# A change to a kernel

A Trainium2 kernel in raw Bass. Each change is traced through the code before it is run; then its result is given, and at the end why.

## The inputs

From the reference program:

~~~python
D_MODEL = 1024
BATCH = 1
SEQ = 512
DEPTH = 2
HEAD_DIM = 64
BLOCK = 128
A_Q_HEADS = 8
A_KV_HEADS = 2
A_WINDOW = 128
B_Q_HEADS = 8
B_KV_HEADS = 2
CMP_LEN = 32
CMP_STRIDE = 16
CMP_HIDDEN = 128
SLC_LEN = 64
N_SLC = 16
N_LOCAL_SLC = 2
B_WINDOW = 512
D_FF = 2816
CONV_WIDTH = 3
ROPE_THETA = 10000.0
EPS = 1e-6
TINY = 1e-30
A_WIDTH = A_Q_HEADS * HEAD_DIM
A_KV_WIDTH = A_KV_HEADS * HEAD_DIM
B_WIDTH = B_Q_HEADS * HEAD_DIM
B_KV_WIDTH = B_KV_HEADS * HEAD_DIM
N_NSA_GATES = 3 * B_Q_HEADS
IN_SIZES = (A_WIDTH, A_KV_WIDTH, A_KV_WIDTH,
            B_WIDTH, B_KV_WIDTH, B_KV_WIDTH, B_KV_WIDTH, B_KV_WIDTH, B_KV_WIDTH, B_KV_WIDTH,
            N_NSA_GATES, D_MODEL, D_MODEL)
IN_COLS = sum(IN_SIZES)
N_A_LAYERS = DEPTH // 2
N_B_LAYERS = DEPTH - N_A_LAYERS
DN_HEADS = 8
DN_HEAD_DIM = D_MODEL // DN_HEADS
DN_WIDTH = DN_HEADS * DN_HEAD_DIM
CONV_K = 4
DN_CHUNK = 64
DA_HEADS = 8
DA_HEAD_DIM = D_MODEL // (2 * DA_HEADS)
DA_V_DIM = 2 * DA_HEAD_DIM
Q_BLOCK = 128
def setup_inputs(seed=0):
    out = dict(first_inputs(seed))
    for name, value in second_inputs(seed + 1).items():
        if name != "x":
            out[name + "_2"] = value
    return out
def setup_inputs(seed=0):
    import zlib
    import numpy as np
    out = dict(_drawn_inputs(seed))
    spreads = {}
    factors = {'cmp_b1': 3.075,
     'ffn_conv_b': 3.242,
     'a_norm_w_2': 6.255,
     'b_lambda_2': 7.12,
     'b_subln_w_2': 6.424}
    for name, (base, spread) in spreads.items():
        noise = np.random.default_rng([zlib.crc32(name.encode()), seed]).standard_normal(out[name].shape)
        drawn = base * np.exp(spread * noise) if base else spread * noise
        out[name] = __import__('jax').numpy.asarray(drawn.astype(out[name].dtype))
    for name, factor in factors.items():
        out[name] = (out[name] * factor).astype(out[name].dtype)
    return out
~~~

## The kernel

This version passes the check below. Parts that the changes do not touch are left out, as marked.

~~~python
from contextlib import ExitStack, contextmanager
import math
import numpy as np
import concourse.bass as bass
from concourse import mybir
F32 = mybir.dt.float32
I32 = mybir.dt.int32
U32 = mybir.dt.uint32
F32R = mybir.dt.float32r
ALU = mybir.AluOpType
ACT = mybir.ActivationFunctionType
AX = mybir.AxisListType.X
P = 128
T = 512
NT = T // P
D = 1024
KD = D // P
LAYERS = 2
# ... lines 19 to 21 left out
FF = 2816
PAIRS = FF // P
# ... lines 24 to 28 left out
ALPHA = (2 * LAYERS) ** 0.25
SCALE = HD ** -0.5
# ... lines 31 to 69 left out
class Sequence:
# ... lines 71 to 79 left out
    def step(self, mark=None, ch=None, inc=1):
        ch = ch or self.chief
        self.n[ch] = self.n.get(ch, 0) + inc
        if mark:
            self.new.marks[self.tag + mark] = {ch: (self.n[ch], [name for name, _ in self.loops])}
        return inc
    def note(self, mark):
        self.new.marks[self.tag + mark] = {ch: (n, [name for name, _ in self.loops])
                                for ch, n in self.n.items() if not ch.startswith("dma")}
# ... lines 89 to 105 left out
    def at(self, mark, of=None, back=None, first=False):
        counts = self.old.marks.get(self.tag + mark) or self.old.marks.get(mark)
        if counts is None:
            return 1
        ch = of or next(iter(counts))
        n, loops = counts[ch]
        return self.value(ch, n, [] if first else loops, back)
    def so_far(self, ch=None):
        ch = ch or self.chief
        return self.value(ch, self.n[ch], [name for name, _ in self.loops])
# ... lines 116 to 142 left out
def build(nc, ins, out, old, new):
    ctx = ExitStack()
    with ctx:
# ... lines 146 to 149 left out
        pe_done, act_done, dve_done, pool_done = (semaphore(n) for n in ("pe_done", "act_done", "dve_done", "pool_done"))
# ... lines 151 to 167 left out
        psum = ctx.enter_context(nc.psum_tensor("psum", [P, 8, 512], F32))
# ... lines 169 to 171 left out
        ident, ones, perm = cc("ident"), cc("ones"), cc("perm")
# ... lines 173 to 216 left out
        sq = sigb
# ... lines 218 to 224 left out
        gate = take(NT, 24)
# ... lines 226 to 291 left out
        eg_b, rs2, total2 = tg_b[0], K0_b, M_b[0]
# ... lines 293 to 318 left out
        total3 = pda[:, 0]
# ... lines 320 to 360 left out
        CHAIN = [(j, kind, qt, [k for k in (qt - 1, qt) if k >= 0] if kind == "A" else list(range(qt + 1)))
                 for j in range(4) for qt in range(NT) for kind in ("A", "cmp", "slc", "win")]
        NP = len(CHAIN)
# ... lines 364 to 385 left out
        def _(sp):
# ... lines 387 to 403 left out
            def used(turn, r):
                sp.wait_ge(slot_used, turn * R + (r + 1))
# ... lines 406 to 439 left out
            sp.wait_ge(dve_done, seq.at("L0.down.g"))
# ... lines 441 to 443 left out
            sp.wait_ge(dve_done, seq.at("L1.n4.t7"))
# ... lines 445 to 451 left out
            for k in range(KD):
                sp.wait_ge(act_done, seq.at(f"m1.x{k}"))
# ... lines 454 to 512 left out
            def at(table):
                return bass.IndirectOffsetOnAxis(ap=table, axis=0)
# ... lines 515 to 565 left out
        def _(pe):
# ... lines 567 to 655 left out
            def sums_in_parts(stage, acc, src, apart, bank=7):
                for n, k in enumerate(apart[:-1]):
                    pe.wait_ge(act_done, seq.at(f"{stage}.sq{k}"))
                    pe.matmul(psum[:, bank, :], ones, src[:, k, :], start=(n == 0), stop=False)
                pe.wait_ge(dve_done, seq.at(f"{stage}.acc"))
                pe.matmul(psum[:, bank, :], ones, acc, start=(len(apart) == 1), stop=False)
                pe.wait_ge(act_done, seq.at(f"{stage}.sq{apart[-1]}"))
                pe.matmul(psum[:, bank, :], ones, src[:, apart[-1], :], start=False, stop=True) \
                    .then_inc(pe_done, seq.step(f"{stage}.ss"))
            def added_sums(stage, acc, bank=7, done="ss", pre="acc"):
                pe.wait_ge(dve_done, seq.at(f"{stage}.{pre}"))
                pe.matmul(psum[:, bank, :], ones, acc, start=True, stop=True) \
                    .then_inc(pe_done, seq.step(f"{stage}.{done}"))
            def column_sums(stage, src, bank=7, pre="sq", done="ss", written=act_done, order=range(KD)):
# ... lines 670 to 672 left out
                mm.then_inc(pe_done, seq.step(f"{stage}.{done}"))
# ... lines 674 to 676 left out
            for l in range(LAYERS):
              with seq.layer(l):
# ... lines 679 to 721 left out
                def gate_step(i):
                    n, k = i // KD, i % KD
                    if k == 0:
                        pe.wait_ge(act_done, seq.at(f"gates.d{n - 1}" if n else "tm.e3"))
                        gate_weights[:] = [v.rearrange("p (k c) -> p k c", c=P) for v in weights()]
                    mm = product(psum[:, 7, :], [v[:, k, :] for v in gate_weights], [v[:, k, :] for v in both],
                                 k == 0, k == KD - 1)
                    if k == KD - 1:
                        mm.then_inc(slot_used, seq.step(f"gates.t{n}", ch="slot"))
                def scores(p):
                    j, kind, qt, kts = CHAIN[p]
                    if p >= 2:
                        pe.wait_ge(act_done, seq.at(f"h{p - 2}.e"))
                    else:
                        pe.wait_ge(dve_done, seq.at(f"rope{len(TURNS) - 1}"))
                        pe.wait_ge(act_done, seq.at("cmp.out"))
                    for g in range(2):
                        rows = slice(HD * g, HD * g + HD)
                        q = {"A": fm[rows, QA + j], "cmp": fm[rows, QB + j]}.get(kind, turned_q[rows, j])
                        keys = kcp[rows, g, :] if kind == "cmp" else \
                            keys_r[rows, KEYS[kind], kts[0] * P:(kts[-1] + 1) * P]
                        pe.matmul(psum[:, 2 * (p % 2) + g, 0:width(p)], q[:, qt * P:(qt + 1) * P], keys,
                                  start=True, stop=True).then_inc(pe_done, seq.step(f"h{p}.S"))
                def turn(p):
                    _, kind, qt, kts = CHAIN[p]
                    pe.wait_ge(dve_done, seq.at(f"h{p}.p"))
                    pe.wait_ge(act_done, seq.at(f"h{p - 1}.t" if p else "tm.e1"))
                    for g in range(2):
                        src = pbuf[:, 2 * (p % 2) + g, :]
                        if kind == "cmp":
                            mm = pe.transpose(psum[0:NC, 4 + g, 0:P], src[:, 0:NC], ident)
                        else:
                            for i in range(len(kts)):
                                c = slice(i * P, (i + 1) * P)
                                mm = pe.transpose(psum[:, 4 + g, c], src[:, c], ident)
                    mm.then_inc(pe_done, seq.step(f"h{p}.T"))
                def weigh(p):
                    j, kind, qt, kts = CHAIN[p]
                    cols_out = slice(0, P) if kind == "A" else slice(P, 2 * P)
                    first, last = kind in ("A", "cmp"), kind in ("A", "win")
                    pe.wait_ge(act_done, seq.at(f"h{p}.t"))
                    if kind == "A":
                        pe.wait_ge(act_done, seq.at(f"out{p // 4 - 1}" if p else "tm.e2"))
                    n = 1 if kind == "cmp" else len(kts)
                    for i in range(n):
                        for g in range(2):
                            dims = slice(HD * g, HD * g + HD)
                            u, acc = 2 * (p % 2) + g, psum[dims, 6, cols_out]
                            if kind == "cmp":
                                mm = pe.matmul(acc, vcp[0:NC, g, dims], ptbuf[0:NC, u, 0:P], start=True, stop=False)
                            else:
                                mm = pe.matmul(acc, values[:, KEYS[kind], kts[i], dims], ptbuf[:, u, i * P:(i + 1) * P],
                                               start=first and i == 0, stop=last and i == n - 1)
                            if i == n - 1:
# ... lines 776 to 790 stand in the diff
                        pe.wait_ge(dve_done, seq.at(f"branch.d{r - 2}"))
                    w = [v.rearrange("p (k c) -> p k c", c=P) for v in weights()]
                    for n in LAST_PAIR_LAST:
# ... lines 794 to 806 left out
                scaled_tile("up", 4, lambda: added_sums("n3", total))
                for r in range(5, 2 * PAIRS):
                    scaled_tile("up", r)
                for k in range(PAIRS):
                    w = [v.rearrange("p (k c) -> p k c", c=P) for v in weights()]
                    pe.wait_ge(dve_done, seq.at(f"down.lo{k}"))
                    for c in ((4, 5, 6, 7, 0, 1, 2, 3) if k == 0 else (7, 0, 1, 2, 3, 4, 5, 6)):
                        if k == 0 and c == 0:
                            pe.wait_ge(dve_done, seq.at(f"up.d{2 * PAIRS - 1}"))
                        mm = product(psum[:, c, :], [v[:, c, :] for v in w], [g_high(k), g_r[:, k, :]],
                                     k == 0, k == PAIRS - 1)
# ... lines 818 to 823 stand in the diff
                    for _ in range(PAD):
                        pe.matmul(psum[:, 7, 0:2], ident, slot()[:, 0:2], start=True, stop=True) \
                            .then_inc(slot_used, seq.step(ch="slot"))
# ... lines 827 to 833 stand in the diff
                    idle_products(5, 5)
            z_weights = []
            z_free = {24: (act_done, "dn.d20"), 25: (act_done, "dn.d21"), 26: (act_done, "dn.d24"),
                      27: (act_done, "nq14.ln"), 28: (dve_done, "d7.M0"), 29: (act_done, "d7.Ts6"),
                      30: (dve_done, "d7.X6"), 31: (dve_done, "d7.lt")}
            def dn_step(n, k):
                if k == 0:
                    if n >= 24:
                        pe.wait_ge(z_free[n][0], seq.at(z_free[n][1]))
                    elif n >= 4:
# ... lines 844 to 849 left out
            def norm_sum(m):
                pe.wait_ge(act_done, seq.at(f"nq{m}.sq"))
                if m in (0, 1):
                    pe.wait_ge(dve_done, seq.at(("ab.g", "ab.dif")[m]))
                elif m >= 14:
                    pe.wait_ge(act_done, seq.at(("dn.d23", "dn.d22")[m - 14]))
                elif m >= 4:
                    pe.wait_ge(act_done, seq.at(f"nq{m - 4}.ln"))
                pe.matmul(psum[:, norm_bank(m), :], ones, norm_sq[m % 4], start=True, stop=True) \
# ... lines 859 to 886 left out
            def prepare(g, i):
# ... lines 888 to 897 left out
                elif i == 2:
                    pe.wait_ge(pool_done, seq.at(f"d{g}.TG"))
                    pe.wait_ge(dve_done, seq.at(f"d{g}.kv"))
                    pe.matmul(psum[:, 6, :], ones, tg_b[0], start=True, stop=True).then_inc(pe_done, seq.step(f"d{g}.rowg"))
                    pe.matmul(psum[:, 7, :], ones, tg_b[1], start=True, stop=True).then_inc(pe_done, seq.step(f"d{g}.rows"))
# ... lines 903 to 933 left out
            def scan(g, i):
# ... lines 935 to 938 left out
                if i == 11:
# ... lines 940 to 942 left out
                    pe.matmul(psum[:, 1, :], ones, osq_b, start=True, stop=True).then_inc(pe_done, seq.step(f"d{g}.oss"))
# ... lines 944 to 1004 left out
            def experts(m, xsrc):
                stage, rs_ = {"m0": ("l0", rs2), "m1": ("l1", rs3)}[m]
# ... lines 1007 to 1022 left out
                for i in range(8):
# ... lines 1024 to 1034 left out
                    mm.then_inc(pe_done, seq.step(f"{m}.tm{i}"))
# ... lines 1036 to 1075 left out
                def down(p, f, value):
# ... lines 1077 to 1131 left out
                row_sums(NT - 1).then_inc(pe_done, seq.step(f"{m}.sum"))
# ... lines 1133 to 1195 left out
            def sums_of(which):
                for hd_, bank in which:
                    pe.wait_ge(act_done, seq.at(f"dan.sq{hd_}"))
                    pe.matmul(psum[:, bank, :], ones, osq[:, hd_, :], start=True, stop=True) \
                        .then_inc(pe_done, seq.step(f"dan.ss{hd_}"))
            done = 0
# ... lines 1202 to 1224 left out
        def _(act):
# ... lines 1226 to 1236 left out
            def cast_weights(passed_over=0):
                r, value = seq.arrival("stream_act")
                act.wait_ge(slot_in[r], value)
                act.wait_ge(slot_used, seq.following("stream_act", -1 - passed_over))
                act.activation(highs[:, r % HIGHS, :], ring[:, r, :], ACT.Copy) \
                    .then_inc(weights_cast, seq.step(ch="cast"))
                seq.step(ch="stream_act")
# ... lines 1244 to 1260 left out
            def highs_and_squares(stage, arrived, gain):
                for k in range(KD):
# ... lines 1263 to 1265 left out
                    act.activation(sq[:, k, :], x[:, k, :], ACT.Square).then_inc(act_done, seq.step(f"{stage}.sq{k}"))
            def rstd(stage, div=D, eps="eps", bank=7):
# ... lines 1268 to 1271 left out
                act.activation(rs, rs, ACT.Exp, scale=-0.5).then_inc(act_done, seq.step(f"{stage}.rs"))
# ... lines 1273 to 1275 left out
            for l in range(LAYERS):
              with seq.layer(l):
                highs_and_squares("n1", (lambda k: act.wait_ge(x_in[k], 16)) if l == 0 else
                                  (lambda k: act.wait_ge(dve_done, seq.at(f"L{l - 1}.n4.x{k}"))), gains[:, l, 0, :])
# ... lines 1280 to 1284 left out
                def turned(i):
# ... lines 1286 to 1289 left out
                    for q in range(4):
                        to, other = slice(32 * q, 32 * q + 32), slice(32 * (q ^ 1), 32 * (q ^ 1) + 32)
                        act.activation(dst[to], fm[other, tile_in, :], ACT.Copy, scale=1.0 if q % 2 else -1.0) \
                            .then_inc(act_done, seq.step(f"turn{i}"))
                for r in range(2, NFM):
# ... lines 1295 to 1300 left out
                    if r == 3:
                        act.wait_ge(pe_done, seq.at("n1.cols"))
                        act.activation(token_rs, psum[:, 7, 0:NT], ACT.Copy).then_inc(act_done, seq.step())
# ... lines 1304 to 1319 left out
                act.activation(vcp[0:NC].rearrange("p g c -> p (g c)"), psum[0:NC, 2, 0:2 * P], ACT.Copy) \
                    .then_inc(act_done, seq.step("cmp.out"))
                logs_and_exponentials()
                cast_weights()
                cast_weights()
                def exps(p):
                    j, kind, _, _ = CHAIN[p]
                    act.wait_ge(dve_done, seq.at(f"h{p}.m"))
                    if p >= 2:
                        act.wait_ge(pe_done, seq.at(f"h{p - 2}.T"))
                    for g in range(2):
                        c, u = cols[:, p % 2, :, g:g + 1], 2 * (p % 2) + g
                        if kind == "A":
                            act.activation(c[:, 3, :], c[:, 1, :], ACT.Exp, bias=sinks[:, j, g:g + 1]) \
                                .then_inc(act_done, seq.step())
                        act.activation(pbuf[:, u, 0:width(p)], psum[:, u, 0:width(p)], ACT.Exp, bias=c[:, 1, :],
                                       scale=SCALE, accum_out=c[:, 2, :]).then_inc(act_done, seq.step(f"h{p}.e"))
                def evict(p):
                    two = slice(2 * (p % 2), 2 * (p % 2) + 2)
                    act.wait_ge(pe_done, seq.at(f"h{p}.T"))
                    if p >= 2:
                        act.wait_ge(pe_done, seq.at(f"h{p - 2}.o"))
                    if CHAIN[p][1] == "cmp":
                        dst, src = ptbuf[0:NC, two, 0:P], psum[0:NC, 4:6, 0:P]
                    else:
                        dst, src = ptbuf[:, two, 0:width(p)], psum[:, 4:6, 0:width(p)]
                    act.activation(dst, src, ACT.Copy).then_inc(act_done, seq.step(f"h{p}.t"))
                def heads_out(q):
                    j, _, qt, _ = CHAIN[4 * q + 3]
                    act.wait_ge(pe_done, seq.at(f"h{4 * q + 3}.o"))
                    act.activation(outs[:, :, j, qt * P:(qt + 1) * P],
                                   psum[:, 6, 0:2 * P].rearrange("p (b c) -> p b c", b=2), ACT.Copy) \
                        .then_inc(act_done, seq.step(f"out{q}"))
                exps(0)
                exps(1)
                act.wait_ge(slot_used, seq.at("tm.s3"))
                for t in (3, 0, 1, 2):
                    act.activation(values[:, :, t, :], psum[:, 4 + t, 0:3 * P].rearrange("p (b c) -> p b c", b=3), ACT.Copy,
# ... lines 1358 to 1376 stand in the diff
                        act.wait_ge(act_done, seq.at(f"out{NP // 4 - 2}"))
                    if k == 3:
                        heads_out(NP // 4 - 1)
                        act.wait_ge(act_done, seq.at(f"out{NP // 4 - 1}"))
                    act.activation(oab8_r[:, k, :], outs[:, k // 4, k % 4, :], ACT.Copy) \
# ... lines 1382 to 1389 left out
                for r in range(8):
                    cast_weights()
# ... lines 1392 to 1394 left out
                for r in range(8):
                    act.wait_ge(slot_used, seq.at(f"out.t{r}"))
                    act.activation(oab8[:, r, :], psum[:, r % 4, :], ACT.Square) \
                        .then_inc(act_done, seq.step(f"n2.sq{r}"))
                    if r == 0:
                        logs_and_exponentials()
                    act.activation(y[:, r, :], psum[:, r % 4, :], ACT.Copy).then_inc(act_done, seq.step(f"out.d{r}"))
                    if r < 6:
                        cast_weights()
                    if r == 5:
                        first_weights(up_high[0:2])
                    if r == 6:
                        first_weights(up_high[2:4])
                        cast_weights(4)
                rstd("n2")
                cast_weights(4)
# ... lines 1411 to 1415 left out
                        .then_inc(act_done, seq.step(f"up.g{i}"))
                def high_g(k):
                    act.wait_ge(dve_done, seq.at(f"up.f{k}"))
# ... lines 1419 to 1425 stand in the diff
                    if 30 <= r < 30 + EARLY:
                        high_g(r - 30)
                gelu(PAIRS - 1)
                act.wait_ge(slot_used, seq.at(f"up.t{2 * PAIRS - 1}"))
                for k in range(PAIRS):
                    if k + HIGHS < PAIRS:
                        cast_weights()
                    for n in LATE_HIGHS[k]:
                        if n >= EARLY + 8:
                            act.wait_ge(slot_used, seq.at(f"down.t{n - EARLY - 8}"))
                        high_g(n)
                    if k == PAIRS - HIGHS - 2:
                        logs_and_exponentials()
# ... lines 1439 to 1463 stand in the diff
                        .then_inc(act_done, seq.step(f"{stage}.sq{k}"))
                act.wait_ge(pe_done, seq.at(f"{stage}.ss"))
                act.activation(rs_, psum[:, banks[1], :], ACT.Ln, bias=cc("lneps"), scale=1.0 / D) \
                    .then_inc(act_done, seq.step())
                act.wait_ge(act_done, seq.so_far())
                act.activation(rs_, rs_, ACT.Exp, scale=-0.5).then_inc(act_done, seq.step(f"{stage}.rs"))
                for k in range(KD):
                    if k == 4 and stage in ROUTED:
                        act.wait_ge(pe_done, seq.at(f"{ROUTED[stage]}.rc"))
                        act.activation(s2("ab")[:, 0:NT + 36], psum[:, 5, 0:NT + 36], ACT.Copy)                             .then_inc(act_done, seq.step(f"{stage}.rc"))
                    act.wait_ge(dve_done, seq.at(f"{stage}.n{k}"))
                    act.activation(x[:, k, :], x[:, k, :], ACT.Identity, bias=norm_rows[:, 2 * which + 1, k:k + 1],
                                   scale=norm_rows[:, 2 * which, k:k + 1]).then_inc(act_done, seq.step(f"{stage}.x{k}"))
                    if stage == "m0" and k:
                        da_high(k - 1)
                if stage == "m0":
                    da_high(KD - 1)
            for k in range(KD):
                act.wait_ge(dve_done, seq.at(f"L{LAYERS - 1}.n4.x{k}"))
                act.activation(xh[:, k, :], x[:, k, :], ACT.Copy).then_inc(act_done, seq.step(f"xdn.hi{k}"))
            def decay_terms():
# ... lines 1485 to 1492 left out
                act.activation(sc[:, 2, :], sc[:, 1, :], ACT.Exp, scale=-1.0).then_inc(act_done, seq.step())
# ... lines 1494 to 1496 left out
            def dn_out(n):
                act.wait_ge(slot_used, seq.at(f"dn.t{n}"))
                if n >= 24:
                    act.activation(z_of(n - 24), psum[:, DN_BANK[n], :], ACT.Copy).then_inc(act_done, seq.step(f"dn.d{n}"))
# ... lines 1501 to 1515 left out
            def norm_square(m):
# ... lines 1517 to 1519 left out
                act.activation(norm_sq[m % 4], (q_of, k_of)[m % 2](m // 2), ACT.Square) \
                    .then_inc(act_done, seq.step(f"nq{m}.sq"))
# ... lines 1522 to 1531 left out
            for n in range(24):
# ... lines 1533 to 1543 left out
                if n == 6:
                    act.wait_ge(pe_done, seq.at("ab.gc"))
                    act.activation(bg[:, GC, :], psum[:, 5, 0:32], ACT.Copy).then_inc(act_done, seq.step("ab.gcc"))
# ... lines 1547 to 1558 left out
            def level_out(g, lev):
# ... lines 1560 to 1562 left out
                act.activation(T1_b[lev % 2], psum[:, 0, :], ACT.Copy).then_inc(act_done, seq.step(f"d{g}.Ts{lev}"))
            def new_values(g, t):
# ... lines 1565 to 1567 left out
                act.activation(vn_b, psum[:, 3, 0:P], ACT.Copy).then_inc(act_done, seq.step(f"d{g}.vn{t}"))
            def out_square(g):
                act.wait_ge(pe_done, seq.at(f"d{g}.o{NT - 1}"))
                act.activation(osq_b, psum[:, 4 + g % 2, :], ACT.Square).then_inc(act_done, seq.step(f"d{g}.osq"))
# ... lines 1572 to 1577 left out
            def out_scale(g):
                act.wait_ge(act_done, seq.at(f"d{g}.ln"))
                act.activation(osq_b, osq_b, ACT.Exp, scale=-0.5).then_inc(act_done, seq.step(f"d{g}.ors"))
            def zo_hi(g):
                act.wait_ge(dve_done, seq.at(f"d{g}.z"))
                act.activation(zo_high[g], z_of(g), ACT.Copy).then_inc(act_done, seq.step(f"zo.hi{g}"))
# ... lines 1584 to 1636 left out
            def experts(m, which):
# ... lines 1638 to 1642 left out
                for i in range(8):
                    t, half, c = i // 2, i % 2, i // 4
                    act.wait_ge(pe_done, seq.at(f"{m}.tm{i}"))
# ... lines 1646 to 1652 left out
                act.activation(rc[:, 9, :], rc[:, 8, :], ACT.Exp).then_inc(act_done, seq.step(f"{m}.e2"))
# ... lines 1654 to 1658 left out
                def cast(p, landed):
                    act.wait_ge(expert_in[mi][p], landed)
                    act.activation(ehigh_r[p], ew[:, p, :], ACT.Copy).then_inc(expert_cast[mi], 1)
                def rows_out(job):
                    act.wait_ge(rows_turned[mi], job + 1)
                    act.activation(xT_high_r.rearrange("p k c -> p (k c)"), psum[:, 0:2, :].rearrange("p b c -> p (b c)"),
                                   ACT.Copy).then_inc(rows_high[mi], 1)
# ... lines 1666 to 1723 left out
            def qk_out(r):
# ... lines 1725 to 1727 left out
                act.activation(dst[:, hd_, :], psum[:, bank, :], ACT.Copy).then_inc(act_done, seq.step(f"qk.d{r}"))
# ... lines 1729 to 1744 left out
            def head_out(hd_):
                act.wait_ge(pe_done, seq.at(f"a{4 * hd_ + 3}.o"))
                act.activation(oda[:, hd_, :], psum[:, 6, :], ACT.Copy).then_inc(act_done, seq.step())
                act.activation(osq[:, hd_, :], psum[:, 6, :], ACT.Square).then_inc(act_done, seq.step(f"dan.sq{hd_}"))
# ... lines 1749 to 1757 left out
            for u in range(NU):
# ... lines 1759 to 1764 left out
                act.activation(ptd[:, u % 2, 0:w], psum[:, 4, 0:w], ACT.Copy).then_inc(act_done, seq.step(f"a{u}.t"))
# ... lines 1766 to 1776 left out
            for k in range(KD):
                act.wait_ge(dve_done, seq.at(f"dan.o{k}"))
                act.activation(kda_r[:, k, :], oda[:, k, :], ACT.Copy).then_inc(act_done, seq.step(f"oo.hi{k}"))
# ... lines 1780 to 1784 left out
        def _(dve):
# ... lines 1786 to 1788 left out
            def split_weights(n, of=None):
                for i in range(n):
                    c = seq.n["stream_dve"]
                    high = highs[:, c % HIGHS, :] if of is None else of[i]
                    dve.wait_ge(weights_cast, seq.following("split"))
                    dve.tensor_tensor(ring_r[:, c % R, :], ring[:, c % R, :], high.bitcast(F32), ALU.subtract).then_inc(weights_split, seq.step(ch="split"))
                    seq.step(ch="stream_dve")
# ... lines 1796 to 1805 left out
            def low_of(stage, k, gain):
                dve.wait_ge(act_done, seq.at(f"{stage}.hi{k}"))
                dve.scalar_tensor_tensor(h_r[:, k, :], x[:, k, :], gain[:, k:k + 1], oab8_r[:, k, :].bitcast(F32),
                                         ALU.mult, ALU.subtract).then_inc(dve_done, seq.step(f"{stage}.lo{k}"))
# ... lines 1810 to 1821 left out
            def sum_of_squares(stage, src, order=range(KD), which=None):
                for n, k in enumerate(order):
                    if which is not None and n not in which:
                        continue
                    dve.wait_ge(act_done, seq.at(f"{stage}.sq{k}"))
# ... lines 1827 to 1832 left out
            def add_up(acc, src, k, first=0):
                if k == first + 1:
                    dve.tensor_tensor(acc, src(first), src(k), ALU.add).then_inc(dve_done, seq.step())
                elif k > first:
                    dve.wait_ge(dve_done, seq.so_far())
                    dve.tensor_tensor(acc, acc, src(k), ALU.add).then_inc(dve_done, seq.step())
            def make_angles():
# ... lines 1840 to 1850 left out
                dve.tensor_scalar(turns, turns, MAGIC, None, ALU.subtract).then_inc(dve_done, seq.step())
# ... lines 1852 to 1874 left out
            for l in range(LAYERS):
              with seq.layer(l):
# ... lines 1877 to 1895 left out
                def rope(which):
                    for i in which:
                        tile_in, dst = TURNS[i]
                        dve.wait_ge(act_done, seq.at(f"turn{i}"))
# ... lines 1900 to 1926 left out
                def maxima(p):
                    j, kind, qt, _ = CHAIN[p]
                    dve.wait_ge(pe_done, seq.at(f"h{p}.S"))
                    banks = psum[:, 2 * (p % 2):2 * (p % 2) + 2, :]
                    if kind == "cmp":
                        s = banks[:, :, 0:NC]
                        m = cc("cmp")[:, NC * qt:NC * (qt + 1)].unsqueeze(1).to_broadcast([P, 2, NC])
                        dve.tensor_tensor(s, s, m, ALU.add).then_inc(dve_done, seq.step())
                    else:
                        d = banks[:, :, width(p) - P:width(p)]
                        dve.tensor_tensor(d, d, cc("causal").unsqueeze(1).to_broadcast([P, 2, P]), ALU.add) \
                            .then_inc(dve_done, seq.step())
                        if kind == "A" and qt:
                            d = banks[:, :, 0:P]
                            dve.tensor_tensor(d, d, cc("band").unsqueeze(1).to_broadcast([P, 2, P]), ALU.add) \
                                .then_inc(dve_done, seq.step())
                    dve.wait_ge(dve_done, seq.so_far())
                    c = cols[:, p % 2]
                    dve.tensor_reduce(c[:, 0, :], banks[:, :, 0:width(p)], AX, ALU.max) \
                        .then_inc(dve_done, seq.step())
                    dve.wait_ge(dve_done, seq.so_far())
                    if kind == "A":
                        dve.scalar_tensor_tensor(c[:, 1, :], c[:, 0, :], -SCALE, minus_sinks[:, j, :],
                                                 ALU.mult, ALU.min).then_inc(dve_done, seq.step(f"h{p}.m"))
                    else:
                        dve.tensor_scalar(c[:, 1, :], c[:, 0, :], -SCALE, 1e24, ALU.mult, ALU.min) \
                            .then_inc(dve_done, seq.step(f"h{p}.m"))
                def normalise(p):
                    j, kind, qt, _ = CHAIN[p]
                    dve.wait_ge(act_done, seq.at(f"h{p}.e"))
                    c = cols[:, p % 2]
                    if kind == "A":
                        dve.tensor_tensor(c[:, 4, :], c[:, 2, :], c[:, 3, :], ALU.add).then_inc(dve_done, seq.step())
                    else:
                        dve.tensor_scalar(c[:, 4, :], c[:, 2, :], TINY, None, ALU.max).then_inc(dve_done, seq.step())
                    dve.wait_ge(dve_done, seq.so_far())
                    dve.reciprocal(c[:, 6, :], c[:, 4, :]).then_inc(dve_done, seq.step())
                    dve.wait_ge(dve_done, seq.so_far())
                    for g in range(2):
                        pb = pbuf[:, 2 * (p % 2) + g, 0:width(p)]
                        if kind == "A":
                            dve.tensor_scalar(pb, pb, c[:, 6, g:g + 1], None, ALU.mult) \
                                .then_inc(dve_done, seq.step(f"h{p}.p"))
                        else:
                            at = 6 * j + 3 * g + {"cmp": 0, "slc": 1, "win": 2}[kind]
                            dve.tensor_scalar(pb, pb, c[:, 6, g:g + 1], gate[:, qt, at:at + 1],
                                              ALU.mult, ALU.mult).then_inc(dve_done, seq.step(f"h{p}.p"))
# ... lines 1974 to 1991 stand in the diff
                    b, a = k // 4, k % 4
                    dve.wait_ge(act_done, seq.at(f"oab.hi{k}"))
                    dve.tensor_tensor(outs_r[:, b, a, :], outs[:, b, a, :], oab8_r[:, k, :].bitcast(F32), ALU.subtract) \
                        .then_inc(dve_done, seq.step(f"oab.lo{k}"))
                for r in range(8):
# ... lines 1997 to 2006 left out
                    split_weights(1)
# ... lines 2008 to 2010 left out
                for r in range(6):
                    sum_of_squares("n2", oab8, range(6), (r,))
                    split_weights(1)
                split_weights(2, of=up_high[0:2])
                sum_of_squares("n2", oab8, range(7), (6,))
                split_weights(2, of=up_high[2:4])
                split_weights(1)
                residual_and_lows("n2", y, lambda k: y[:, k, :], gains[:, l, 1, :],
                                  lambda k: low_of("n3", k, gains[:, l, 2, :]))
                sum_of_squares("n3", sq)
                split_weights(1)
# ... lines 2022 to 2026 left out
                def low_g(k):
                    dve.wait_ge(act_done, seq.at(f"down.hi{k}"))
                    dve.tensor_tensor(g_r[:, k, :], g_ff[:, k, :], g_high(k).bitcast(F32), ALU.subtract) \
                        .then_inc(dve_done, seq.step(f"down.lo{k}"))
# ... lines 2031 to 2036 left out
                for r in range(2 * PAIRS):
                    pair, half = r // 2, r % 2
                    u, c, w = U[:, r % 4, :], tmp[:, 2 * (pair % 2) + half, :], conv[:, r, :]
                    if r + 1 < 2 * PAIRS - 1:
# ... lines 2041 to 2045 left out
                        dve.wait_ge(dve_done, seq.so_far())
                        dve.scalar_tensor_tensor(c, u[:, q:T + q], w[:, q:q + 1], c, ALU.mult, ALU.add) \
                            .then_inc(dve_done, seq.step(f"up.v{r}"))
                    if half == 0:
# ... lines 2050 to 2056 stand in the diff
                    if 31 <= r < 31 + EARLY:
                        low_g(r - 31)
                finish(PAIRS - 1)
                seq.note("down.g")
                for k in range(PAIRS):
                    if k + HIGHS < PAIRS:
                        split_weights(1)
                    for n in LATE_HIGHS[k]:
                        low_g(n)
# ... lines 2066 to 2072 stand in the diff
                for c in range(4):
                    dve.tensor_copy(h[:, c, :], psum[:, c, :]).then_inc(dve_done, seq.step(f"down.d{c}"))
                dve.wait_ge(dve_done, seq.at("down.d3"))
                if l + 1 < LAYERS:
# ... lines 2077 to 2079 left out
                else:
                    def next_low(k):
                        with seq.layer():
                            dve.wait_ge(act_done, seq.at(f"xdn.hi{k}"))
                            dve.tensor_tensor(xl[k], x[:, k, :], xh[:, k, :].bitcast(F32), ALU.subtract) \
# ... lines 2085 to 2095 stand in the diff
                scale_rows(stage, rs_)
            def scale_rows(stage, rs_):
                dve.wait_ge(act_done, seq.at(f"{stage}.rs"))
                dve.wait_ge(dve_done, seq.so_far())
                for k in range(KD):
                    if stage in ROUTED:
                        dve.wait_ge(pe_done, seq.at(f"{ROUTED[stage]}.lk{k}"))
                    dve.tensor_tensor(x[:, k, :], x[:, k, :], rs_, ALU.mult) \
                        .then_inc(dve_done, seq.step(f"{stage}.n{k}"))
                    if stage == "m0" and k >= 3:
                        low("xda", k - 3, xlow3_r, x, sq3_r)
                if stage == "m0":
# ... lines 2108 to 2115 left out
            def chunks(v):
                return v.rearrange("p (t c) -> p t c", c=P)
            def step(*args, mark=None, op=None):
# ... lines 2119 to 2125 stand in the diff
                ab = psum[:, 4, 0:64].rearrange("p (t c) -> p t c", c=16)
                dve.wait_ge(act_done, seq.at("ab.beta"))
                step(th(sc[:, 0, :]), ab[:, :, 8:16], rows(s2("dtb")), ALU.add, op=dve.tensor_tensor)
# ... lines 2129 to 2146 left out
            for n in range(24):
# ... lines 2148 to 2158 left out
                if n >= 4:
                    split_weights(1)
# ... lines 2161 to 2217 left out
            def level_step(g, lev):
                X, M = X_b[g % 3], M_b[g % 2]
                if lev < 6:
                    dve.wait_ge(pe_done, seq.at(f"d{g}.MT{lev}"))
                    dve.wait_ge(dve_done, seq.so_far())
                    dve.tensor_tensor(M, M, psum[:, 1, :], ALU.subtract).then_inc(dve_done, seq.step(f"d{g}.M{lev}"))
# ... lines 2224 to 2226 left out
                dve.tensor_tensor(X, X, psum[:, 2, :], ALU.subtract).then_inc(dve_done, seq.step(f"d{g}.X{lev}"))
# ... lines 2228 to 2266 left out
            for h_ in range(DH + 1):
                lv, sn, pr, old_ = h_ < DH, h_ >= 1, h_ + 1 < DH, h_ >= 2
                for i in range(12):
# ... lines 2270 to 2294 left out
                    split_weights(len(z_done(h_, i)))
# ... lines 2296 to 2304 left out
            def add_mix(stage, r, ps):
                dve.scalar_tensor_tensor(x[:, r, :], x[:, r, :], ALPHA, ps, ALU.mult, ALU.add) \
# ... lines 2307 to 2314 left out
            for r in range(8):
                dve.wait_ge(slot_used, seq.at(f"wo.t{r}"))
                add_mix("l0", r, psum[:, WO_BANK[r % 4], :])
                if r in (2, 3):
                    fold_router(f"m{r - 2}", 2 * (r - 2))
# ... lines 2320 to 2329 stand in the diff
                dve.wait_ge(act_done, seq.at({"m0": "l0.rc", "m1": "l1.rc"}[m]))
                for t in range(NT):
                    dve.scalar_tensor_tensor(lg[:, t, :], psum[:, LOGIT_BANK[t], 0:36], rs_column[:, t:t + 1],
                                             bias_logits, ALU.mult, ALU.add).then_inc(dve_done, seq.step())
                meet(f"{m}.route")
                seq.note(f"{m}.start")
# ... lines 2336 to 2344 left out
                step(g0, gl, across(col(0), NG), ALU.subtract, op=TT, mark=f"{m}.ge")
# ... lines 2346 to 2349 left out
                step(g3, g2, 1.0, BIG, ALU.subtract, ALU.mult, op=TS)
                dve.wait_ge(act_done, seq.at(f"{m}.gx"))
                reduce(col(1), g1, ALU.add)
                dve.reciprocal(col(2), col(1)).then_inc(dve_done, seq.step())
# ... lines 2354 to 2414 left out
                dve.wait_ge(act_done, seq.at(f"{m}.e2"))
                step(col(10), col(9), 1.0, None, ALU.add, op=TS)
                dve.reciprocal(col(11), col(10)).then_inc(dve_done, seq.step())
# ... lines 2418 to 2432 left out
                def split(p, value):
                    dve.wait_ge(expert_cast[mi], value)
                    TT(ew_r[p], ew[:, p, :], ehigh_r[p].bitcast(F32), ALU.subtract).then_inc(expert_split[mi], 1)
                def rows_rest(job):
                    dve.wait_ge(rows_high[mi], job + 1)
                    TT(xT_low_r.rearrange("p k c -> p (k c)"), psum[:, 0:2, :].rearrange("p b c -> p (b c)"),
                       xT_high_r.rearrange("p k c -> p (k c)").bitcast(F32), ALU.subtract).then_inc(rows_low[mi], 1)
# ... lines 2440 to 2442 left out
                def hidden_rest(job):
                    dve.wait_ge(hidden_high[mi], job + 1)
                    TT(hT_low_r.rearrange("p f c -> p (f c)"), psum[:, 6, :],
                       hT_high_r.rearrange("p f c -> p (f c)").bitcast(F32), ALU.subtract).then_inc(hidden_low[mi], 1)
# ... lines 2447 to 2496 left out
            def maxima2(u):
# ... lines 2498 to 2500 left out
                banks = psum[:, 2 * (u % 2):2 * (u % 2) + 2, :]
                dve.tensor_tensor(banks[:, :, w - P:w], banks[:, :, w - P:w], rows(cc("causal"), 2), ALU.add) \
                    .then_inc(dve_done, seq.step())
                dve.wait_ge(dve_done, seq.so_far())
                dve.tensor_reduce(c[:, 0:2], banks[:, :, 0:w], AX, ALU.max).then_inc(dve_done, seq.step())
# ... lines 2506 to 2508 left out
            def combine(u):
# ... lines 2510 to 2513 left out
                dve.reciprocal(c[:, 6:8], c[:, 4:6]).then_inc(dve_done, seq.step())
# ... lines 2515 to 2523 left out
            split_weights(1)
            for u in range(NU):
# ... lines 2526 to 2528 left out
                split_weights(len(FILL_DONE.get(u - 1, ())))
# ... lines 2530 to 2535 left out
            for r in range(8):
                dve.wait_ge(slot_used, seq.at(f"wo2.t{r}"))
                add_mix("l1", r, psum[:, r % 4, :])
# ... lines 2539 to 2548 stand in the diff
    c = np.zeros((P, CC_COLS), np.float32)
    def put(name, a):
        c[:, CC[name][0]:CC[name][1]] = a
    i = np.arange(P)
    put("ident", np.eye(P))
    put("ones", np.ones((P, P)))
# ... lines 2555 to 2688 left out
~~~

## The check

Each version is built for the chip and then run in the instruction-level simulator with its race detector on. The run must end, and the outputs must be finite and agree with the reference within bounds. A version can fail by a data race, a semaphore race, a deadlock, NaN or inf, wrong values, a read of memory that it has not written, or a refusal by the build. The simulator fills memory that was never written with NaN and refuses most reads of bytes that still belong to an earlier tile.

## Change 1, to the kernel above

~~~diff
--- before.py
+++ after.py
@@ -776,15 +776,18 @@
                                 mm.then_inc(pe_done, seq.step(f"h{p}.o"))
                 pe.wait_ge(act_done, seq.at("n1.col"))
                 token_major("tm", both, TM_COLS, banks=(4, 5, 6, 7), between=cmp_out)
-                for p in range(NP):
+                for p in range(0, NP, 2):
                     if p + 2 < NP:
                         scores(p + 2)
+                        scores(p + 3)
                     gate_step(2 * p)
                     turn(p)
                     gate_step(2 * p + 1)
-                    if p:
-                        weigh(p - 1)
-                weigh(NP - 1)
+                    gate_step(2 * p + 2)
+                    turn(p + 1)
+                    gate_step(2 * p + 3)
+                    weigh(p)
+                    weigh(p + 1)
                 for r in range(8):
                     a, b = 2 * (r % 2), 2 * (r % 2) + 1
                     if r >= 2:
@@ -818,6 +821,7 @@
                         if k == PAIRS - 1 and c != 6:
                             mm.then_inc(pe_done, seq.step(f"down.c{c}"))
                     mm.then_inc(slot_used, seq.step(f"down.t{k}", ch="slot"))
+                pe.wait_ge(dve_done, seq.at("down.d7"))
                 sums_in_parts("n4", total, sq, (5, 6))
                 pe.wait_ge(act_done, seq.at("n4.ln"))
                 if l == LAYERS - 1:
@@ -827,7 +831,11 @@
                 idle_products(3, 7)
             def layer_norm_sums(stage, sq, acc=None, banks=(7, 6)):
                 if acc is not None:
-                    added_sums(stage, acc, banks[0], done="sum")
+                    pe.wait_ge(dve_done, seq.at(f"{stage}.acc"))
+                    pe.matmul(psum[:, banks[0], :], ones, acc, start=True, stop=False)
+                    pe.wait_ge(dve_done, seq.at(f"{stage}.r{KD - 1}"))
+                    pe.matmul(psum[:, banks[0], :], ones, x[:, KD - 1, :], start=False, stop=True) \
+                        .then_inc(pe_done, seq.step(f"{stage}.sum"))
                     idle_products(2, 5)
                 column_sums(stage, sq, banks[1])
                 if stage == "m0":
@@ -1358,19 +1366,22 @@
                                    scale=token_rs[:, t:t + 1]).then_inc(act_done, seq.step())
                     act.activation(gate[:, t, :], psum[:, 4 + t, GATE_C:TM_COLS], ACT.Exp, scale=minus_token_rs[:, t:t + 1]) \
                         .then_inc(act_done, seq.step(f"tm.e{t}"))
-                for p in range(NP):
-                    if 1 < p + 1 < NP:
-                        exps(p + 1)
+                for p in range(0, NP, 2):
                     evict(p)
-                    if p == 1:
+                    if p + 2 < NP:
+                        exps(p + 2)
+                    evict(p + 1)
+                    if p + 2 < NP:
+                        exps(p + 3)
+                    if p == 0:
                         cast_weights()
-                    if p and p % 4 == 0:
-                        heads_out(p // 4 - 1)
-                    if p % 4 == 3:
+                    if p % 4 == 2:
                         n = p // 4
                         act.wait_ge(slot_used, seq.at(f"gates.t{n}"))
                         act.activation(big[:, n * T:(n + 1) * T], psum[:, 7, :], ACT.Copy) \
                             .then_inc(act_done, seq.step(f"gates.d{n}"))
+                        if n < NP // 4 - 1:
+                            heads_out(n)
                         cast_weights()
                 for k in LAST_PAIR_LAST:
                     if k == 0:
@@ -1419,7 +1430,7 @@
                     act.activation(g_high(k), g_ff[:, k, :], ACT.Copy) \
                         .then_inc(act_done, seq.step(f"down.hi{k}"))
                 for r in range(2, 2 * PAIRS):
-                    if r >= 4:
+                    if r == 3 or r >= 5:
                         cast_weights()
                     if r % 2 == 1 and r >= 3:
                         gelu((r - 3) // 2)
@@ -1439,25 +1450,23 @@
                 passed = PAD if l == LAYERS - 1 else 0
                 seq.step(ch="stream_act", inc=passed)
                 first_weights(next_high)
-                cast_weights(4 + passed)
+                if l + 1 < LAYERS:
+                    cast_weights(4)
                 for c in (7, 0, 1, 2, 3, 4, 5, 6):
                     if c == 6:
                         act.wait_ge(slot_used, seq.at(f"down.t{PAIRS - 1}"))
-                    elif c == 7:
-                        act.wait_ge(dve_done, seq.at("down.d7"))
                     else:
                         act.wait_ge(pe_done, seq.at(f"down.c{c}"))
-                    act.activation(sq[:, c, :], h[:, 7, :] if c == 7 else psum[:, c, :], ACT.Square) \
+                    act.activation(sq[:, c, :], psum[:, c, :], ACT.Square) \
                         .then_inc(act_done, seq.step(f"n4.sq{c}"))
                 rstd("n4")
                 cast_weights(4 + passed)
+                if l + 1 == LAYERS:
+                    cast_weights(4 + passed)
             def da_high(k):
                 act.wait_ge(act_done, seq.at(f"m0.x{k}"))
                 act.activation(sq3_r[:, k, :], x[:, k, :], ACT.Copy).then_inc(act_done, seq.step(f"xda.hi{k}"))
             def layer_norm(stage, which, sq_, rs_, banks=(7, 6)):
-                act.wait_ge(pe_done, seq.at(f"{stage}.sum"))
-                act.activation(rs_, psum[:, banks[0], :], ACT.Copy, scale=(ALPHA if stage in ("m0", "m1") else 1.0) / D) \
-                    .then_inc(act_done, seq.step(f"{stage}.mu"))
                 for k in range(KD):
                     act.wait_ge(dve_done, seq.at(f"{stage}.c{k}"))
                     act.activation(sq_[:, k, :], x[:, k, :], ACT.Square) \
@@ -1974,18 +1983,21 @@
                 maxima(0)
                 maxima(1)
                 split_weights(1)
-                for p in range(NP):
-                    if 1 < p + 1 < NP:
-                        maxima(p + 1)
-                    normalise(p)
-                    if p == 0:
-                        dve.wait_ge(act_done, seq.at("tm.e2"))
-                        flat_gate = gate.rearrange("p t c -> p (t c)")
-                        dve.tensor_scalar(flat_gate, flat_gate, 1.0, None, ALU.add).then_inc(dve_done, seq.step())
-                        dve.wait_ge(dve_done, seq.so_far())
-                        dve.reciprocal(flat_gate, flat_gate).then_inc(dve_done, seq.step())
-                        dve.wait_ge(dve_done, seq.so_far())
-                    if p % 4 == 1:
+                normalise(0)
+                dve.wait_ge(act_done, seq.at("tm.e2"))
+                flat_gate = gate.rearrange("p t c -> p (t c)")
+                dve.tensor_scalar(flat_gate, flat_gate, 1.0, None, ALU.add).then_inc(dve_done, seq.step())
+                dve.wait_ge(dve_done, seq.so_far())
+                dve.reciprocal(flat_gate, flat_gate).then_inc(dve_done, seq.step())
+                dve.wait_ge(dve_done, seq.so_far())
+                for p in range(0, NP, 2):
+                    if p + 2 < NP:
+                        maxima(p + 2)
+                    normalise(p + 1)
+                    if p + 2 < NP:
+                        maxima(p + 3)
+                        normalise(p + 2)
+                    if p % 4 == 0:
                         split_weights(1)
                 split_weights(1)
                 for k in LAST_PAIR_LAST:
@@ -2050,7 +2062,7 @@
                         seq.note(f"up.c{pair}")
                     if r == 2 * PAIRS - 3:
                         up_out(2 * PAIRS - 1)
-                    if 2 <= r <= 2 * PAIRS - 3:
+                    if 1 <= r <= 2 * PAIRS - 3 and r != 2 * PAIRS - 4:
                         split_weights(1)
                     if half and pair:
                         finish(pair - 1)
@@ -2066,7 +2078,8 @@
                 passed = PAD if l == LAYERS - 1 else 0
                 seq.step(ch="stream_dve", inc=passed)
                 split_weights(4, of=next_high)
-                split_weights(1)
+                if l + 1 < LAYERS:
+                    split_weights(1)
                 dve.wait_ge(pe_done, seq.at("down.c7"))
                 dve.tensor_copy(h[:, 7, :], psum[:, 7, :]).then_inc(dve_done, seq.step("down.d7"))
                 sum_of_squares("n4", sq, (7, 0, 1, 2, 3, 4))
@@ -2085,11 +2098,10 @@
                                 .then_inc(dve_done, seq.step(f"xdn.lo{k}"))
                 residual_and_lows("n4", h, lambda k: psum[:, k, :] if 4 <= k < 7 else h[:, k, :], gains[:, l, 3, :], next_low)
             def centre(stage, k, rs_):
-                dve.wait_ge(act_done, seq.at(f"{stage}.mu"))
-                if stage in ("m0", "m1"):
-                    dve.wait_ge(dve_done, seq.at(f"{stage}.r{k}"))
-                dve.tensor_tensor(x[:, k, :], x[:, k, :], rs_, ALU.subtract) \
-                    .then_inc(dve_done, seq.step(f"{stage}.c{k}"))
+                dve.wait_ge(pe_done, seq.at(f"{stage}.sum"))
+                dve.wait_ge(dve_done, seq.at(f"{stage}.r{k}"))
+                dve.scalar_tensor_tensor(x[:, k, :], psum[:, 7, :], -(ALPHA if stage in ("m0", "m1") else 1.0) / D,
+                                         x[:, k, :], ALU.mult, ALU.add).then_inc(dve_done, seq.step(f"{stage}.c{k}"))
             def layer_norm(stage, rs_):
                 for k in range(KD):
                     centre(stage, k, rs_)
@@ -2119,7 +2131,7 @@
                 op(*args).then_inc(dve_done, seq.step(mark))
                 dve.wait_ge(dve_done, seq.so_far())
             dve.memset(U3, 0.0).then_inc(dve_done, seq.step("dn.zeros"))
-            split_weights(1)
+            split_weights(2)
             def decay_terms():
                 dve.wait_ge(small_in, seq.at("small2"))
                 dve.wait_ge(pe_done, seq.at("ab.t"))
@@ -2320,10 +2332,11 @@
                 seq.note(f"wo.d{r}")
                 if r < 8 - HIGHS:
                     split_weights(1)
-                if r:
+                if 0 < r < KD - 1:
                     dve.wait_ge(dve_done, seq.at(f"l0.r{r}"))
-                add_up(total2, lambda k: x[:, k, :], r)
-            seq.note("l0.acc")
+                if r < KD - 1:
+                    add_up(total2, lambda k: x[:, k, :], r)
+                    seq.note("l0.acc")
             layer_norm("l0", rs2)
             def experts(m):
                 dve.wait_ge(pe_done, seq.at(f"{m}.lk{KD - 1}"))
@@ -2539,10 +2552,11 @@
                 seq.note(f"wo2.d{r}")
                 if r < 8 - HIGHS:
                     split_weights(1)
-                if r:
+                if 0 < r < KD - 1:
                     dve.wait_ge(dve_done, seq.at(f"l1.r{r}"))
-                add_up(total3, lambda k: x[:, k, :], r)
-            seq.note("l1.acc")
+                if r < KD - 1:
+                    add_up(total3, lambda k: x[:, k, :], r)
+                    seq.note("l1.acc")
             layer_norm("l1", rs3)
             experts("m1")
 def constants():
~~~

### Trace

1. The hunks, in order.
- H1, PE chain loop: steps by 2; `scores(p+2)`, `scores(p+3)`, `turn(p)`, `turn(p+1)`, `weigh(p)`, `weigh(p+1)`; banks 0-7; `pe_done`, `act_done`.
- H2, PE: new wait on `down.d7` before `sums_in_parts("n4")`, bank 7.
- H3, PE `layer_norm_sums`: two matmuls into `banks[0]`, the second reads `x[:, 7, :]`.
- H4, ACT chain loop: `evict(p)`, `exps(p+2)`, `evict(p+1)`, `exps(p+3)`; `heads_out(n)` moves behind `gates.d{n}`.
- H5, ACT: `cast_weights` at r == 3 instead of r == 4.
- H6, ACT: last layer's cast moves behind `rstd`; the square for c == 7 reads `psum[:, 7, :]` after `down.c7`; the `mu` copy goes.
- H7, DVE chain loop: `maxima(p+2)`, `normalise(p+1)`, `maxima(p+3)`, `normalise(p+2)`; `cols`, `pbuf`.
- H8, DVE: split at r = 1 added, at r = 40 removed.
- H9, DVE: last layer's `split_weights(1)` dropped.
- H10, DVE `centre`: reads `psum[:, 7, :]`, waits `sum` and `r{k}`.
- H11: `split_weights(2)`.
- H12, H13: `add_up` stops at r = 6; `acc` noted there.

2. H1/H4/H7, first trips: is there a cycle? NP = 4·4·4 = 64. In trip p = 0 the PE starts with `scores(2)`, which waits `h0.e`, and `scores(3)`, which waits `h1.e`. Both come from `exps(0)` and `exps(1)` before the loop. `turn(0)` waits `h0.p` from `normalise(0)`, now ahead of the DVE loop, and `tm.e1`. `turn(1)` waits `h1.p` and `h0.t`. DVE runs `maxima(2)` (needs `h2.S`, issued already), then `normalise(1)`. ACT runs `evict(0)`, which needs only `h0.T`. `exps(2)` needs `h2.m` and `h0.T`. `evict(1)` needs `h1.T`. `weigh(0)` and `weigh(1)` wait `h0.t` and `h1.t`. In trip p = 2, `scores(4)` and `scores(5)` wait `h2.e` and `h3.e`, both issued in ACT's trip 0. Every wait points backwards.

3. Trip p = 4: `weigh(4)` is kind A and waits `out0`. ACT issues `heads_out(0)` in trip 2, after `gates.t0` and on `h3.o`. `gate_step(7)` gives `gates.t0` in PE trip 2 (steps 4..7), and `weigh(3)` ends that trip. `gate_step(8)` waits `gates.d0`, also from ACT trip 2. `exps(5)` before it needs `h5.S` and `h3.T`, both from PE trip 2. In the last trip, p = 62, the gate steps are 124..127 and n = 15 skips `heads_out`, which `k == 3` issues later. DVE normalises 1..63 in the loop. No cycle appears.

4. Shared buffers in the chain. `maxima(p+2)` writes `cols[:, p%2]` rows 0 and 1. `exps(p)` read row 1 and is ordered by `h{p}.e` → `h{p+2}.S`. `exps(p+3)` writes row 2 and `pbuf`, read by `normalise(p+1)`; the order is `h{p+1}.p` → `h{p+1}.T` → the wait in `exps`. `normalise(p+2)` waits `h{p+2}.e`. Banks 4-5: `turn(p+1)` waits `h{p}.t`. `ptbuf`: `evict(p)` waits `h{p-2}.o`. Bank 6: `heads_out(n)` reads after `h{4n+3}.o`; the next writer `weigh(4n+4)` waits `out{n}`. `h{p}.S` and `h{p}.o` are marked per g and the later mark stands. These hazards close on those waits.

5. Weight stream counts in the chain. ACT casts: before, 1 + 16; after, 1 + 16. DVE splits: before 16 (p%4 == 1), after 16 (p%4 == 0). The split at p = 4 waits on the cast of ACT trip 2, which follows `heads_out(0)`, needing only PE trip 2; that PE trip needs `normalise(3)` from DVE trip 2. Closed. H5 keeps 40 casts (r = 3, 5..43). H8 keeps 40 splits (1..41 without 40). H6, H9 and H11 move one cast and one split together. The bodies of `weights()` and `scaled_tile` are left out, so the timing of H5 and H8 against the PE cannot be formed.

6. H6, bank 7 after the down projection. The PE marks `down.c7` at k = 21, where c = 7 comes first. DVE, unchanged:
`dve.wait_ge(pe_done, seq.at("down.c7"))`
`dve.tensor_copy(h[:, 7, :], psum[:, 7, :])` → `down.d7`.
ACT before the change waited `down.d7` for c == 7 and read `h[:, 7, :]` in SBUF. That wait goes with the removed branch. ACT now runs `act.wait_ge(pe_done, seq.at("down.c7"))` and `act.activation(sq[:, 7, :], psum[:, 7, :], ACT.Square)`.

7. Does anything order those two reads of bank 7, all 128 partitions? DVE's last waits on ACT before the copy are on `weights_cast`: `split_weights(4, of=next_high)` and, in layer 0, `split_weights(1)`. Those casts stand before the square on ACT, so they say nothing of it. The first DVE wait on `n4.sq7` is in `sum_of_squares`, after the copy. ACT's waits from `first_weights(next_high)` to the square are `slot_in`, `slot_used` and `pe_done`; none follows `down.d7`, which H2 gives only to the PE. Both engines are released by the same increment. The Trainium skill, page "PSUM — Partial Sum Buffer", states that two different engines on one bank and quadrant at once raise `PSUM_COLLISION`, a ScalarE read against a VectorE read included, and that colliding readers mostly get wrong data. This pair is unordered in layer 0 on every schedule: a bank conflict.

8. For banks 0..3 the order holds: the DVE copies follow `sum_of_squares("n4", sq, (7, 0, 1, 2, 3, 4))`, which waits each `n4.sq{k}`. Bank 7 alone lacks such a link.

9. H2: the first matmul of `sums_in_parts` overwrites bank 7. It waits `down.d7` (DVE read done) and `n4.sq5`, which follows `sq7` on `act_done`. The write is ordered after both reads.

10. H3/H12/H13. `add_up` covers r = 1..6, so `acc` = x0+…+x6; the second matmul adds x7 after `r7`, with `start=True` on the first only. Sum complete. `centre` overwrites `x[:, 7, :]` only after `sum`, so the PE read comes first. The read of `x` and the `acc` mark on `dve_done` are legal operands as printed.

11. H10: `x = psum·(−α/D) + x`, with 1.0 in place of α outside `m0` and `m1`, equals the old `x − mu`. One tensor input from PSUM, output in SBUF: legal. The variance goes to `banks[1]` = 6 by default, so bank 7 is read by DVE alone. A later writer of bank 7 behind `sq{k}` is ordered through `c{k}`. Whether a caller passes other banks, and whether marks `m0.r{k}` and `m1.r{k}` are the same as before, lies in omitted lines; these stages come after both layers in any case.

12. Weighing. No deadlock, count mismatch or illegal operand shows in the printed lines. The one certain fault is in steps 6 and 7: ACT's square and DVE's copy read `psum[:, 7, :]` after the same `down.c7` with no wait between them, first met at the end of layer 0. The remaining doubt is whether the detector treats two reads of one bank as a conflict; the skill's rule counts it as one. The forecast is a data race in the form of a PSUM bank conflict on bank 7.

Verdict before the run: it fails with a data race (chance of passing: 36 in 100).

### Result

The version failed with a data race.

~~~text
PsumBankConflict: PSUM bank conflict (core 0): DVE READ(psum) and the earlier Activation READ(psum) both use PSUM bank 7, partitions 0-31, and nothing orders them: the earlier instruction is Activation instruction #559 and engine DVE is only synchronized with Activation instructions through #558.
Prior Instruction I-15361 : ACT Activation wait:S[pe_done]>=390 out=[dt.float32@arena_set+7680:[[37464, 128], [1, 512]]] in=[dt.float32@psum_set+3584:[[4096, 128], [1, 512]], 0, 1, 0] func=ActivationFunctionType.Square  update:S[act_done]++1
Current Instruction I-20105 : DVE TensorCopy wait:S[pe_done]>=390 out=[dt.float32@arena_set+18432:[[37464, 128], [1, 512]]] in=[dt.float32@psum_set+3584:[[4096, 128], [1, 512]]]  update:S[dve_done]++1
~~~

## Trying a fix

Steps 6 and 7 found this. ACT instruction #559 (I-15361) is the square, the DVE TensorCopy (I-20105) the copy to `h[:, 7, :]`; both wait for `pe_done` 390, and DVE knows ACT only through #558. Waiting for `n4.sq7` before the copy keeps ACT's direct PSUM read.

~~~diff
--- before.py
+++ after.py
@@ -2082,4 +2082,5 @@
                     split_weights(1)
                 dve.wait_ge(pe_done, seq.at("down.c7"))
+                dve.wait_ge(act_done, seq.at("n4.sq7"))
                 dve.tensor_copy(h[:, 7, :], psum[:, 7, :]).then_inc(dve_done, seq.step("down.d7"))
                 sum_of_squares("n4", sq, (7, 0, 1, 2, 3, 4))
~~~

The copy now follows ACT's read, and the PE's wait for `down.d7` covers both. No count moves. ACT reaches the square without needing `down.d7`, so no cycle shows. What may still be hidden is in the later hunks: `l0.acc` now precedes `l0.r7`, so the PE could write bank 7 too early if `WO_BANK[3]` is 7, and `centre` fixes bank 7 whatever banks a caller passes. Those values are left out. Chance of passing: 77 in 100.

The patched version passed the check.

The run confirms that the wait for `n4.sq7` orders the two reads of bank 7; it was the simulator's check, and the patched version was not run on a chip. The patch cures the fault and keeps the Square's direct read of PSUM; VectorE's copy now waits for the Square and for what stands before it on ScalarE. The forecast's doubts about `WO_BANK[3]` and the callers' banks rested on left-out lines; the run reported no fault there, but no hunk was tested alone.

## Why change 1 failed

The rule is in the Trainium skill, "PSUM — Partial Sum Buffer": two different engines must not use one bank and quadrant at once, read against read included. Before the change the Square read `h[:, 7, :]` in SBUF after `down.d7`, so VectorE alone read the down projection's result in bank 7. A chip would be harmed too when the reads overlap: the page reports `PSUM_COLLISION` and mostly wrong data for colliding readers (this kernel on a chip: not run).

The trace in hindsight. Steps 6 and 7 decided it, and they hold. The message settles step 12's doubt: two reads count as a conflict. It does not name the layer, but its count of 390 fits layer 0: the attention chain alone adds 5 to `pe_done` for each of its 64 steps, 320 in a layer. Step 5 left the timing of H5 and H8 open, step 11 the callers' banks and the `r{k}` marks, and steps 7 and 8 leaned on the partly omitted `sum_of_squares`; the patched version keeps those lines and passes the check. The trace named no second fault.

To carry over. When a read moves from an SBUF copy to the PSUM bank itself, list every other engine that reads or writes that bank in the same quadrants and check that waits order the accesses; waiting on the same producer mark does not order two readers.
